# Hybrid Fourier and Hyena mixing block followed by a squared-ReLU MLP

A Trainium2 kernel in Tile, and a series of changes to it. Each change is traced through the code, then its result is given.

The kernel normalises and projects the tokens, mixes them with a Fourier path and a Hyena long-convolution path, projects the result and adds a residual, then applies a two-layer MLP. The projection and MLP products run on TensorE with each fp32 operand split into a high and a low float32r part, three matmuls per term in `mm3`. The MLP layers use seven block products, "m1" to "m7", whose operands are blocks or their sums and differences, such as those made by `combine`, `fc1_sums` and `sums`. Intermediate tensors pass through DRAM scratch such as `kd`, `bd`, `ad` and `x2d`, and SBUF pools made with `reuse_waits="tile"` take over bytes tile by tile. Data and slot dependencies are tracked automatically, and `behind` adds orders between chosen instructions.

## The inputs

The reference program's inputs, by name, type and shape:

~~~text
x: float32 [1, 2048, 1024]
g_mix: float32 [1, 1024]
w_in: float32 [1, 1024, 2048]
conv_w: float32 [1, 3, 1536]
conv_b: float32 [1, 1536]
filt_w0: float32 [1, 33, 64]
filt_b0: float32 [1, 64]
filt_w_inner: float32 [1, 2, 64, 64]
filt_b_inner: float32 [1, 2, 64]
filt_freq: float32 [1, 64]
filt_w_out: float32 [1, 64, 2048]
long_d: float32 [1, 2, 512]
g_fourier: float32 [1, 512]
g_hyena: float32 [1, 512]
w_out: float32 [1, 1024, 1024]
g_mlp: float32 [1, 1024]
w_fc1: float32 [1, 1024, 4096]
w_fc2: float32 [1, 4096, 1024]
g_final: float32 [1024]
~~~

## The kernel

This version passes the check below. Parts that the changes do not touch are left out, as marked.

~~~python
import math
from contextlib import ExitStack
import numpy as np
import concourse.bass as bass
import concourse.tile as tile
from concourse import mybir
from concourse._compat import with_exitstack
F32 = mybir.dt.float32
FR = mybir.dt.float32r
BF16 = mybir.dt.bfloat16
AF = mybir.ActivationFunctionType
ALU = mybir.AluOpType
EPS = 1e-5
MAX_DECAY = math.log(1e-2) / 0.3
MIN_DECAY = math.log(1e-2) / 1.5
TAU = 2.0 * math.pi
MAGIC = 1.5 * 2.0**23
TAU_PARTS = (6.28125, 0.0019350051879882812, 3.019916e-07)
PI_IN = 3.1415925
def _tables():
    f32, f64 = np.float32, np.float64
    tau = 2.0 * np.pi
    T = {}
# ... lines 24 to 83 left out
    FF = np.zeros((64, 2, 17, 2, 2, 64), f64)
# ... lines 85 to 89 left out
    R = np.zeros((2, 64, 128), f64)
# ... lines 91 to 108 left out
P = 128
NT = 16
ORDER = ("m1", "m2", "m6", "m5", "m7", "m3", "m4")
@with_exitstack
def hybrid_block(ctx: ExitStack, tc: tile.TileContext, A, out):
    nc = tc.nc
    DRAM, PSUM = bass.MemoryType.DRAM, bass.MemoryType.PSUM
    dram = ctx.enter_context(tc.tile_pool(name="dram", bufs=1, space=DRAM))
    def scratch(name, shape):
        return dram.tile(shape, F32, tag=name, name=name)
# ... lines 119 to 129 left out
    cpool = ctx.enter_context(tc.tile_pool(name="cpool", bufs=1))
    ps = ctx.enter_context(tc.tile_pool(name="ps", bufs=2, space=PSUM))
    banks = {"n": 0, "other": None, "stack": ctx.enter_context(ExitStack())}
    small = ctx.enter_context(tc.tile_pool(name="small", bufs=8))
    def pool(name, side="left"):
        return tc.tile_pool(name=name, bufs=1, side=side, reuse_waits="tile")
    def psum(name):
        banks["stack"].close()
        banks["other"] = banks["stack"].enter_context(tc.tile_pool(name=name, bufs=1, space=PSUM, reuse_waits="tile"))
        banks["two"] = name == "psd"
    def pa(nm):
        banks["n"] += 1
        pl, tag = (ps, "a") if banks["two"] or banks["n"] % 2 else (banks["other"], "b")
        return pl.tile([P, 512], F32, tag=tag, name=nm, bufs=4)
    def pair(nm):
        return banks["other"].tile([P, 2, 512], F32, tag="d", name=nm, bufs=2)
    psum("psb")
    def load(pl, tag, shape, src, bufs=1, queue=nc.sync):
        t = pl.tile(shape, F32, tag=tag, name=tag, bufs=bufs)
        queue.dma_start(t, src)
        return t
    ident = load(cpool, "ident", [P, P], A["ident"], 1, nc.scalar)
    gmix = load(cpool, "gmix", [P, 8], A["g_mix"], 1, nc.scalar)
    ones = cpool.tile([P, P], F32, tag="ones", name="ones")
    nc.vector.memset(ones, 1.0)
    def split(hi, lo, src, scale=None, eng=None):
        eng = eng or nc.vector
        if scale is None:
            return nc.scalar.copy(hi, src), eng.tensor_sub(lo, src, hi)
        if eng is nc.gpsimd:
            nc.scalar.mul(src, src, scale)
            return split(hi, lo, src, None, eng)
        return nc.scalar.mul(hi, src, scale), eng.scalar_tensor_tensor(out=lo, in0=src, scalar=scale, in1=hi, op0=ALU.mult, op1=ALU.subtract)
    def behind(later, first):
        order = mybir.DependencyInfo(mybir.DependencyClass.NoSync, mybir.DependencyReason.DATA)
        for x in later:
            tc.add_manual_dep(x.ins, first.ins.name, order, reason="queue order")
    def mm3(o, lh, ll, rh, rl, start, stop, more=False):
        a = nc.tensor.matmul(o, lhsT=lh, rhs=rh, start=start, stop=False, skip_group_check=more)
        nc.tensor.matmul(o, lhsT=lh, rhs=rl, start=False, stop=False, skip_group_check=more)
        return a, nc.tensor.matmul(o, lhsT=ll, rhs=rh, start=False, stop=stop, skip_group_check=more)
    def rsqrt(v, pl, nm, keep=None, s=None):
        r = pl.tile(list(v.shape), F32, tag=f"rc_{nm}", name=f"rc_{nm}")
        q = pl.tile(list(v.shape), F32, tag=f"nw_{nm}{keep or ''}", name=f"nw_{nm}", bufs=keep)
        if s is None:
            s = pl.tile(list(v.shape), F32, tag=f"sq_{nm}", name=f"sq_{nm}")
# ... lines 176 to 188 left out
    def rms(src, width, junk, nm, keep=None):
        ssq = small.tile([P, 1], F32, tag="ssq", name=f"ssq_{nm}")
        squared[:] = [nc.scalar.activation(junk, src, AF.Square, accum_out=ssq)]
        v = small.tile([P, 1], F32, tag="var", name=f"v_{nm}")
        nc.vector.tensor_scalar(out=v, in0=ssq, scalar1=1.0 / width, scalar2=EPS, op0=ALU.mult, op1=ALU.add)
        return rsqrt(v, small, "s", keep)
    def transposed(src, nm):
        for b in (0, 4):
            pt = pa(f"pt_{nm}")
            for k in range(4):
                nc.tensor.transpose(pt[:, 128 * k : 128 * k + 128], src[:, 128 * (b + k) : 128 * (b + k) + 128], ident)
            yield b, pt.rearrange("p (k t) -> p k t", k=4)
    x_t = A["x"].rearrange("(p t) d -> p t d", t=NT)
    def fourier_weights(wp):
# ... lines 203 to 207 left out
        for k in range(9):
            if k < 8:
# ... lines 210 to 213 left out
                wt[k] = wp.tile([P, 4, 128], F32, tag="wt", name="wt", bufs=2)
                nc.scalar.copy(wt[k], p.rearrange("p (c d) -> p c d", c=4))
            if k:
# ... lines 217 to 219 left out
                wr = wp.tile([P, 512], F32, tag="wr", name="wr", bufs=2)
# ... lines 221 to 223 left out
    def filter_hidden(fh):
        yield
        with tc.high_priority(offset=120):
            w0 = load(fh, "w0", [66, P], A["filt_w0"])
            wi = load(fh, "wi", [P, 2, P], A["filt_wi"])
            fb = fh.tile([P, 16], F32, tag="fb", name="fb")[:, 0:4]
            nc.sync.dma_start(fb, A["filt_bf"])
            first = load(fh, "feat", [66, 512], A["feat"][:, 0:512], 2)
        for half in range(2):
            cur = {}
            for layer in range(3):
                for q in (2 * half, 2 * half + 1):
# ... lines 236 to 239 left out
                    a = fh.tile([P, 512], F32, tag="arg", name="arg", bufs=2)
                    nc.vector.tensor_scalar(out=a, in0=p, scalar1=fb[:, layer : layer + 1], scalar2=fb[:, 3:4], op0=ALU.add, op1=ALU.mult)
                    n = fh.tile([P, 512], F32, tag="turn", name="turn")
# ... lines 243 to 247 left out
                    if layer < 2:
                        cur[q] = fh.tile([P, 512], F32, tag="hid", name="hid", bufs=2)
# ... lines 250 to 252 left out
                    emb = fh.tile([P, 512], F32, tag="emb", name="emb", bufs=2)
# ... lines 254 to 257 left out
    def weights_in(wp, sets, stage, fetch):
        w = {}
        for h, s in enumerate(sets):
            src = wfd if s < 0 else A["w_in"][:, (1536, 512, 1024)[s] : (1536, 512, 1024)[s] + 512]
            for k in range(8):
                hi, lo = (wp.tile([P, 512], FR, tag=f"{n}{h}{k}", name=f"{n}{h}{k}") for n in ("wh", "wl"))
# ... lines 264 to 266 left out
                if tag != "xt":
                    t = pl.tile([P, 512], F32, tag=tag, name="st", bufs=bufs)
                    loaded[:] = [nc.sync.dma_start(t, src[128 * k : 128 * k + 128, :])]
                elif k % 2 == 0:
                    two = pl.tile([P, 2, 512], F32, tag=tag, name="st2", bufs=bufs)
# ... lines 272 to 283 left out
    SINGLE = (1, 3, 5, 7)
    def doubled(i, q):
        both = kd[i // 2][i % 2].rearrange("h p s x -> h (p s) x")[:, :, 1024 * q : 1024 * q + 1024]
        behind([nc.sync.dma_start(both[1], both[0])], fetched[0])
    def project(ip, fx, cps, sets, uf):
# ... lines 289 to 291 left out
        def fetch(i):
            if uf is None and i < NT:
                t = order[i]
                xts[t] = fx.tile([P, 1024], F32, tag="xt", name="xt", bufs=2)
                for c in (slice(0, 512), slice(512, 1024)) if i == 0 else (slice(0, 1024),):
                    nc.sync.dma_start(xts[t][:, c], x_t[:, t, c])
        def norm(t, xt):
            junk = xt if t == 15 else ip.tile([P, 1024], BF16, tag="junk", name="junk")
# ... lines 300 to 302 left out
        def front(t):
            xh = ip.tile([P, 8, P], FR, tag="xh", name="xh", bufs=2)
            xl = ip.tile([P, 8, P], FR, tag="xl", name="xl", bufs=2)
            xc = ip.tile([P, 8, P], F32, tag="xc", name="xc", bufs=2)
            if uf is None:
                xt = xts[t]
                for b, pt in transposed(xt, "x"):
                    nc.scalar.copy(xc[:, b : b + 4], pt)
                    split(xh[:, b : b + 4], xl[:, b : b + 4], xc[:, b : b + 4])
                nc.sync.dma_start(xtd[t], xc)
                if t < 15:
                    norm(t, xt)
            else:
                nc.scalar.dma_start(xc, xtd[t])
                split(xh, xl, xc)
            return xh, xl
        def convolve(t, h, s, p, r):
            cp, cw = cps[h], cws[s]
            def term(j, tag, bufs):
                m = cp.tile([P, 512], F32, tag=f"{tag}_{h}", name=tag, bufs=bufs)
                nc.vector.scalar_tensor_tensor(out=m, in0=p, scalar=r, in1=cw[:, j, :], op0=ALU.mult, op1=ALU.mult)
                return m
            def neighbour(j, d):
                full = cp.tile([P, 512], F32, tag=f"m2_{h}", name="full")
                nc.scalar.mul(full, p, r)
                m = cp.tile([P, 512], F32, tag=f"nb{j}_{h}", name="nb")
# ... lines 329 to 337 left out
            def finish(acc, m, tt):
                nc.vector.tensor_add(acc, acc, m)
                gates.append(nc.sync.dma_start(gd[s][:, tt, :], acc))
# ... lines 341 to 367 left out
        for at, (i, h) in enumerate(parts):
            t = order[i]
            xh, xl = fronts[i]
            if w is None:
# ... lines 372 to 379 left out
                for j, n in enumerate(sets):
                    if n >= 0:
                        cws[n] = cps[j].tile([P, 4, 512], F32, tag=f"cw{j}", name=f"cw{j}")
# ... lines 383 to 402 left out
        if uf is not None:
            line.append(filled)
    def turned(dst, c, src):
        return nc.vector.transpose(dst.rearrange("p c f e -> p c e f")[:, 8 * c : 8 * c + 8], src)
    def ordered(x):
        if len(line) > 1:
            behind([x], line.pop())
        line.append(x)
        return x
    def fourier(fp, uf, e1f, ffs):
        groups = [(0,)] + [(f, f + 1) for f in range(1, 17, 2)]
        G = fp.tile([P, 128, 32, 2], F32, tag="Gf", name="Gf")
# ... lines 415 to 419 left out
        def rows(i):
            n, p = len(groups[i]), pa("pf2")
            neg = fp.tile([P, 2, P], F32, tag="neg", name="neg", bufs=2)[:, 0:n]
# ... lines 423 to 438 left out
            sb = fp.tile([P, 2, 2, 62], F32, tag="sb", name="sb", bufs=2)[:, 0:n]
            nc.scalar.copy(sb, v[:, :, 132:256].rearrange("p s (c j) -> p s c j", c=2))
            row = fp.tile([P, 2, 388], F32, tag="row", name="row", bufs=2)[:, 0:n]
            def part(c, w):
                return row[:, :, c : c + 2 * w].rearrange("p s (c j) -> p s c j", c=2)
# ... lines 444 to 452 left out
    def filters(ctx, tp, fp, gp, zp, zzs, norms, emb, wo, e1k, f2, dk8, tabs, fourier_steps):
        longd = fp.tile([P, 16], F32, tag="longd", name="longd")[:, 0:8]
# ... lines 455 to 457 left out
        class Unit:
            def __init__(self, i):
                self.i, self.ct, self.n = i, i // 2, i % 2
            def decay(self, k):
                if k < 2:
                    decs[k] = fp.tile([P, 8, 128], F32, tag="dec", name="dec", bufs=2)
                elif k == 2:
                    two = tp.tile([P, 2, 8, 128], F32, tag="dec2", name="dec2")
# ... lines 466 to 469 left out
            def generate(self, k):
                self.multiply(k, self.raw(k))
            def raw(self, k):
                if k == 0:
                    if self.i in (1, 3):
                        if self.i == 1:
                            both.append(zp.tile([P, 2, 8, 32, 16], F32, tag="zz", name="k"))
                        self.k = both[0][:, self.i // 2]
                    else:
                        self.k = (sp[0] if self.i == 5 else fp).tile([P, 8, 32, 16], F32, tag="kc" if self.i == 5 else "k", name="k", bufs=1 if self.i == 5 else 2)
                    self.acc = fp.tile([P, 4, 128], F32, tag="acc", name="acc", bufs=2)
# ... lines 481 to 491 left out
            def multiply(self, k, p, first=None):
                new = self.k.rearrange("p c l j -> p l c j")[:, 8 * k : 8 * k + 8]
                made = nc.vector.tensor_mul(new, p.rearrange("p q (l c j) -> p (q l) c j", l=4, c=8), decs[k].rearrange("p l (c j) -> p l c j", c=8))
                if first is not None:
                    behind([made], first)
                if self.n == 1 and self.i < 7:
                    for j in ((0,), (1,), (), (2, 3))[k]:
                        units[self.i + 1].decay(j)
                if k == 0:
                    zero, end = self.k[0:1, :, 0, :], self.k[32:33, :, 0, :]
                    lag0 = fp.tile([1, 128], F32, tag="lag0", name="lag0", bufs=2).rearrange("p (c j) -> p c j", c=8)
                    nc.scalar.copy(lag0, end)
                    nc.vector.tensor_add(zero, zero, lag0)
                    nc.vector.memset(end, 0.0)
                for q in range(2):
                    sq = self.acc if k == 0 and q == 0 else fp.tile([P, 4, 128], F32, tag="sqr", name="sqr", bufs=2)
                    a = nc.scalar.square(sq.rearrange("p l (c j) -> p l c j", c=8), new[:, 4 * q : 4 * q + 4])
                    if step < 4:
                        acts.append(a)
                    if sq is not self.acc:
                        nc.gpsimd.tensor_add(self.acc, self.acc, sq)
                if k == 3:
                    nc.gpsimd.tensor_add(self.acc[:, 0:2, :], self.acc[:, 0:2, :], self.acc[:, 2:4, :])
                    summed[:] = [nc.gpsimd.tensor_add(self.acc[:, 0, :], self.acc[:, 0, :], self.acc[:, 1, :])]
            def normalise(self):
                p = pa("psum_k")
                ordered(nc.tensor.matmul(p[:, 0:1], lhsT=self.acc[:, 0, :], rhs=ones[:, 0:1], start=True, stop=True))
                self.v = fp.tile([P, 1], F32, tag="vk", name="vk", bufs=2)
                nc.vector.tensor_scalar(out=self.v, in0=p[:, 0:1], scalar1=EPS, scalar2=None, op0=ALU.add)
                self.root = fp.tile([P, 1], F32, tag="sq_k", name="sq_k", bufs=2)
                nc.scalar.sqrt(self.root, self.v)
            def scales(self):
                v = self.v
                self.sc = rsqrt(v, fp, "k", 8, self.root)
                self.dk = fp.tile([P, 1], F32, tag="dk", name="dk", bufs=2)
                j = 4 * self.n + self.ct
                nc.vector.tensor_scalar(out=self.dk, in0=v, scalar1=self.sc, scalar2=longd[:, j : j + 1], op0=ALU.mult, op1=ALU.mult)
                if self.n:
                    both = fp.tile([P, 1], F32, tag="both", name="both", bufs=2)
                    nc.vector.tensor_scalar(out=both, in0=self.sc, scalar1=units[self.i - 1].sc, scalar2=None, op0=ALU.mult)
                    self.diag = fp.tile([P, 128], F32, tag="diag", name="diag")
# ... lines 533 to 542 left out
            def stage1(self, r):
                if r == 0:
                    self.G = (sp[0] if self.n else gp).tile([P, 64, 32, 2], F32, tag=f"Gk{self.n}", name="Gk")
# ... lines 546 to 558 left out
            def stage2(self, q):
# ... lines 560 to 562 left out
                if q % 2 == 0:
                    self.ks = sp[0].tile([P, 8, 128], F32, tag="ks", name="ks", bufs=3)
# ... lines 565 to 577 left out
        SOLO = 11
        FOURIER = (4, 4, 4, 4, 2, 1, 1, 1, 1, 2, 1)
        LOAD = {24: 0, 25: 1, 26: 2, 27: 3}
        SCALE = {33 + 2 * j + h: [(j, 2 * h), (j, 2 * h + 1)] for j in range(4) for h in range(2)}
        for step in range(44):
# ... lines 583 to 608 left out
            if step == 33:
                for j, tag in enumerate(("emb", "dec2")):
                    tabs.append(tp.tile([P, 16, P], F32, tag=tag, name="f2h"))
                    for f in range(0, 16, 8):
                        nc.sync.dma_start(tabs[j][:, f : f + 8], A["f2"][:, 16 * j + f : 16 * j + f + 8])
            if step in LOAD:
                ts = slice(4 * LOAD[step], 4 * LOAD[step] + 4)
                if not zzs:
                    zzs.append(zp.tile([P, NT, 512], F32, tag="zz", name="zz"))
# ... lines 618 to 622 left out
    def hyena(hp, wp, rp, zz, e1, b1, f2, a2, work):
        def big(nm):
            return (rp if nm == "W" else wp).tile([P, 64, 32, 2], F32, tag=nm, name=nm, bufs=1 if nm == "W" else 2)
        class Block:
# ... lines 627 to 630 left out
            def load(self):
                self.xg = hp.tile([P, NT, 128], F32, tag="xg", name="xg", bufs=2)
                nc.sync.dma_start(self.xg, gd[1 + self.n][:, :, self.cs])
            def spectrum(self, q):
                if self is blocks[7] and q > 3:
                    if q == 4:
                        self.room = rp.tile([P, 4, 2, 4, 128], F32, tag="W", name="ks4")
                    ks = self.room[:, q - 4]
                elif self is blocks[0] and q < 4:
                    if q == 0:
                        self.room = rp.tile([P, 4, 2, 4, 128], F32, tag="W", name="ks4")
                    ks = self.room[:, q]
                else:
                    ks = hp.tile([P, 2, 4, 128], F32, tag="ks", name="ks", bufs=4)
                src = kd[self.ct][self.n].rearrange("h p s x -> (h p) s x")[:, :, 512 * q : 512 * q + 512]
                with tc.high_priority(offset=4000) if self is blocks[0] and q < 4 else ExitStack():
                    fetched[:] = [nc.sync.dma_start(ks.rearrange("p s f c -> p s (f c)"), src)]
                if q == 0:
                    behind([nc.scalar.copy(ks[64:65, 0, 0, :], ks[64:65, 1, 0, :])], acts[-1])
                    for h in (0, 64):
                        behind([nc.gpsimd.memset(ks[h : h + 1, 1, 0, :], 0.0)], summed[0])
                return ks
            def first(self, c):
                if c == 0:
                    self.G = big("G")
                p = pa("pz1")
                lo = 128 * self.ct + 16 * c
                for sp in range(2):
                    nc.tensor.matmul(p[:, 256 * sp : 256 * sp + 256], lhsT=e1[:, sp, :], rhs=zz[:, :, lo : lo + 16], start=True, stop=True)
                turned(self.G, c, p.rearrange("p (l c e) -> p c e l", c=8, e=2))
            def second(self, q):
# ... lines 662 to 666 left out
                zs = hp.tile([P, 4, 128], F32, tag="zs", name="zs", bufs=4)
                nc.scalar.mul(zs[0:64], p3[64:128], -1.0)
                nc.scalar.copy(zs[64:128], p3[0:64])
                y = hp.tile([P, 4, 128], F32, tag="y", name="y", bufs=5)
# ... lines 671 to 674 left out
            def inverse(self, q):
                if q == 0:
                    self.V = big("V")
                p = pa("pv")
                for j in range(4):
                    nc.tensor.matmul(p[:, 128 * j : 128 * j + 128], lhsT=a2[:, 4 * q + j, :], rhs=self.y[q][:, j, :], start=True, stop=True)
                nc.scalar.copy(self.V[:, :, 4 * q : 4 * q + 4].rearrange("p c f e -> p f c e"), p.rearrange("p (f c e) -> p f c e", f=4, e=2))
            def turn(self, c):
                if c == 0:
                    self.W = big("G" if self is blocks[6] else "W")
                turned(self.W, c, self.V.rearrange("p c f e -> p c e f")[:, 8 * c : 8 * c + 8])
            def gate(self, q):
                p = pa("pb")
                for sp in range(2):
                    h = slice(64 * sp, 64 * sp + 64)
                    rows = self.W[:, :, 16 * sp + 4 * q : 16 * sp + 4 * q + 4].rearrange("p c l e -> p l c e")
                    nc.tensor.matmul(p[h], lhsT=b1[:, h], rhs=rows, start=True, stop=True)
                nc.vector.tensor_mul(
                    zz[:, 4 * q : 4 * q + 4, self.cs], p.rearrange("p (t c) -> p t c", t=4), self.xg[:, 4 * q : 4 * q + 4, :]
                )
        LAG = 3
        TURNS = ((0,), (1,), (2, 3), (4, 5), (6, 7))
        LAST = ((0,), (1, 2), (3, 4), (5, 6), (7,))
        FIRSTS = ((0, 1), (2, 3), (4,), (5,), (6,), (7,), (), ())
# ... lines 699 to 706 left out
        for i in range(8):
            cur, old, older, new = (blocks[j] if 0 <= j < 8 else None for j in (i, i - 1, i - 2, i + 1))
            for q in range(8):
# ... lines 710 to 723 left out
                if old and q == 3:
                    old.load()
                if i == 7:
                    if q == 1:
                        cur.ahead.update((k, cur.spectrum(k)) for k in range(2, 4))
                        ahead = work.ahead(hp, cur.y[0][:, 0, 0:1])
                        next(ahead)
                        cur.ahead.update((k, cur.spectrum(k)) for k in range(4, 8))
                    elif q == 5:
                        for k in range(4):
                            work.load(hp, k)
                    elif q == 7:
                        next(ahead)
                    elif q == 6:
                        cur.load()
                if new:
                    for c in FIRSTS[q]:
                        new.first(c)
                if 1 <= i < 5 and q % 2:
                    doubled(SINGLE[i - 1], q // 2)
        old, older = blocks[7], blocks[6]
        for q in range(8 - LAG, 8):
            old.inverse(q)
        for k in range(0, 4):
            work.weights(hp, k)
        for q in range(4):
            older.gate(q)
        next(ahead)
        for c in range(8):
            old.turn(c)
        for q in (0, 2):
            next(ahead)
            old.gate(q)
            old.gate(q + 1)
            if q == 0:
                work.norms(hp)
        for k in range(4, 8):
            work.weights(hp, k)
    class Out:
        def __init__(self, wp, zp, zz, gy):
            self.wp, self.zp, self.zz, self.gy, self.w, self.begun = wp, zp, zz, gy, [], {}
            self.raw, self.r = {}, {}
        def load(self, hp, k):
            self.raw[k] = hp.tile([P, 2, 4, 128], F32, tag="ks", name="ost", bufs=4).rearrange("p s f c -> p (s f c)")
            nc.sync.dma_start(self.raw[k], A["w_out"][128 * k : 128 * k + 128, :])
        def weights(self, hp, k):
            if k not in self.raw:
                self.load(hp, k)
            if k % 2 == 0:
                n = "GVGV"[k // 2]
                self.pair = self.wp.tile([P, 32, 128], F32, tag=n, name=n, bufs=2).bitcast(FR).rearrange("p (n f) c -> p n (f c)", n=4)
            hi, lo = (self.pair[:, 2 * (k % 2) + j, :] for j in range(2))
            split(hi, lo, self.raw[k], self.gy[:, k : k + 1], nc.gpsimd if k in (2, 3) else None)
            self.w.append((hi, lo))
        def fourier_rows(self, t, pl, tag, bufs, late=None):
            yf = pl.tile([P, 4, P], F32, tag=tag, name="yf", bufs=bufs)
            if late is not None:
                nc.scalar.copy(yf[:, 0, 0:1], late)
            src = yfd.rearrange("(b q) f c -> q f b c", b=2)
            dst = yf.rearrange("p (b n) c -> p b (n c)", b=2)
            nc.sync.dma_start(dst[0:64], src[:, t, :, 0:256])
            fetched[:] = [nc.sync.dma_start(dst[64:128], src[:, 16 - t, :, 132:388] if t else src[:, 16, :, 0:256])]
            return yf.rearrange("p n c -> p (n c)")
        def parts(self, yn, yh, yl, t=0):
            pt = pa("pt_y")
            for k in range(4):
# ... lines 790 to 792 left out
        def norms(self, hp):
            for t in tokens[0:2]:
                junk = hp.tile([P, 512], BF16, tag="yjunk", name="yjunk")
                self.r[t] = rms(self.zz[:, t, :], 512, junk, "h")
        def multiply(self, p, parts, g, h):
            cols = slice(512 * h, 512 * h + 512)
            for k in range(4):
                w = self.w[4 * g + k]
                mm3(p, parts[0][:, k, :], parts[1][:, k, :], w[0][:, cols], w[1][:, cols], g == 0 and k == 0, g == 1 and k == 3)
        def ahead(self, hp, late):
# ... lines 803 to 806 left out
            for y in rows:
                junk = hp.tile([P, 512], BF16, tag="yjunk", name="yjunk")
                nc.scalar.mul(y, y, rms(y, 512, junk, "f"))
            yield
            for t, yn in zip(tokens, rows):
                fronts.append(self.parts(yn, *(hp.tile([P, 4, P], F32, tag="y", name=n, bufs=5).bitcast(FR) for n in ("yh", "yl")), t))
# ... lines 813 to 819 left out
    def project_out(op, work, rp, b):
# ... lines 821 to 836 left out
        ):
            op.tile(shape, dt, tag=tag, name=tag, bufs=bufs)
        def front(t):
            r = []
            for g in range(2):
                if g == 0 and t in work.begun:
                    r.append(None)
                    continue
                y = work.zz[:, t, :] if g else work.fourier_rows(t, op, "oyf", 2)
                yn = op.tile([P, 512], F32, tag="oyn", name="oyn", bufs=2)
                yh, yl = (op.tile([P, 4, P], FR, tag=n, name=n, bufs=4) for n in ("oyh", "oyl"))
                nc.scalar.mul(yn, y, work.r[t] if g and t in work.r else rms(y, 512, yn, "fh"[g]))
                r.append(work.parts(yn, yh, yl, 0 if g else t))
            return r
        def back(t, f, z):
            xt = op.tile([P, 1024], F32, tag="oxt", name="oxt", bufs=2)
            nc.sync.dma_start(xt, x_t[:, t, :])
            x2 = op.tile([P, 1024], F32, tag="ox2", name="ox2", bufs=2)
            for h in range(2):
                if f:
                    p = pa("po")
                    work.multiply(p, f, 0, h)
                else:
                    p = work.begun[t][h]
                cols = slice(512 * h, 512 * h + 512)
                work.multiply(p, z, 1, h)
                nc.vector.tensor_add(x2[:, cols], p, xt[:, cols])
            nc.sync.dma_start(x2d[:, t, :], x2)
            return x2
        def rows_up(x2, wait=()):
            hm = op.tile([P, 1024], F32, tag="hm", name="hm")
            r = rms(x2, 1024, hm, "m")
            nc.vector.scalar_tensor_tensor(out=hm, in0=x2, scalar=r, in1=gml, op0=ALU.mult, op1=ALU.mult)
            for t in wait:
                nc.scalar.copy(t[:, 0:4:2, 0:1], hm[:, 0:2].rearrange("p (k f) -> p k f", k=2))
            dst = op.tile([P, 8, P], F32, tag="raw", name="raw", bufs=3)
            for b, pt in transposed(hm, "m"):
                nc.scalar.copy(dst[:, b : b + 4], pt)
            return dst
        def combine(blk, j, left, right):
            b11, b21, b12, b22 = left[:, 0:4], left[:, 4:8], right[:, 0:4], right[:, 4:8]
            t1, t2, t3, t4 = (op.tile([P, 4, P], F32, tag="tb", name=n, bufs=4) for n in ("t1", "t2", "t3", "t4"))
            eng = nc.vector if 4 * blk + j == 7 else nc.gpsimd
            eng.tensor_sub(t1, b12, b11)
            eng.tensor_sub(t2, b22, t1)
            eng.tensor_sub(t3, b22, b12)
            eng.tensor_sub(t4, b21, t2)
            for n, src in {"m1": b11, "m2": b21, "m3": b22, "m4": t4, "m5": t1, "m6": t2, "m7": t3}.items():
                nc.sync.dma_start(bd[blk][n][:, :, 128 * j : 128 * j + 128], src)
        fronts, old, left = [front(t) for t in tokens[0:3]], None, None
        early = {}
        for i in range(NT + 1):
            if i == 11:
                wa, wb = fc1_weights(rp, 0, 0, old[:, 0:1])
                a11, a12 = wa[:, 0:4], wa[:, 4:8]
                sums = [op.tile([P, 4, P], F32, tag=f"es{j}", name=f"es{j}") for j in range(2)] + [a11, a12]
                for n, src in (("m1", a11), ("m2", a12), ("m5", sums[0]), ("m6", sums[1])):
                    if n == "m5":
                        fc1_sums(nc.gpsimd, wa, wb, sums)
                    early[n] = [op.tile([P, 4, P], FR, tag=f"ea{h}{n}", name=f"ea{h}{n}") for h in "hl"]
                    split(*early[n], src, None, nc.gpsimd)
            if i == 15:
                zf = work.zp.tile([P, NT, 512], FR, tag="zz", name="zf")
# ... lines 900 to 904 left out
            else:
# ... lines 906 to 908 left out
                following = fc1_weights(rp, 1, 1)
                ahead = {}
                for n, tag, src in (("m1", "oyn", following[0][:, 0:4]), ("m2", "oyf", following[0][:, 4:8])):
                    ahead[n] = [op.tile([P, 4, P], FR, tag=tag, name=f"eb{h}{n}", bufs=2) for h in "hl"]
                    split(*ahead[n], src)
                for n, tag in (("m5", "G"), ("m6", "V"), ("m3", "G"), ("m7", "V")):
                    t = work.wp.tile([P, 32, 128], F32, tag=tag, name=f"b{n}", bufs=2).bitcast(FR).rearrange("p (n f) c -> p n (f c)", n=8)
                    b[n] = t[:, 0:4], t[:, 4:8]
                for n in ("m5", "m6", "m7", "m3"):
                    fc1_load(b, 0, n)
            if 2 <= i < NT - 1:
                fronts.append(front(tokens[i + 1]))
            if i == 1:
                gml = load(op, "gml", [P, 1024], A["g_mlp"].broadcast_to([P, 1024]))
            if old is not None:
                up = rows_up(old, [b[n][0] for n in ("m5", "m6", "m7")] if i == NT else ())
                if i % 2:
                    left = up
                else:
                    with tc.high_priority(offset=450 if i == NT else 0):
                        combine(*divmod((i - 1) // 2, 4), left, up)
            old = x2
        with tc.high_priority(offset=500):
            for n in ("m5", "m6"):
                fc1_split(b, n)
        begun += [pa(f"p1{n}") for n in "vum"]
        for p, n in zip(begun[3:], ("m1", "m2")):
            fc1_product(p, ahead[n], b[n], True)
        fc1_product(begun[2], early["m5"], b["m5"], True)
        m1, c = (t.rearrange("p k f -> p (k f)") for t in sums[0:2])
        nc.scalar.copy(m1, begun[0])
        fc1_activate(c, begun[1], m1, nc.scalar, 0, "m1")
        fc1_product(begun[0], early["m6"], b["m6"], False)
        return (wa, wb), following, begun
    w1v = A["w_fc1"].rearrange("(k p) f -> p k f", p=P)
    def fc1_weights(rp, f, pair, late=None):
        r = []
        for j, i in enumerate((f, f + 16)):
            t = rp[:, 2 * pair + j, :].rearrange("p (k f) -> p k f", k=8)
            if late is not None:
                nc.scalar.copy(t[:, 0, 0:1], late)
            behind([nc.sync.dma_start(t, w1v[:, :, 128 * i : 128 * i + 128])], fetched[0])
            r.append(t)
        return r
    def fc1_load(b, blk, n):
        nc.sync.dma_start(b[n][1].bitcast(F32), bd[blk][n])
    def fc1_split(b, n, eng=None):
        hi, lo = b[n]
        return [split(hi[:, k], lo[:, k], lo[:, k].bitcast(F32), None, eng) for k in (slice(0, 2), slice(2, 4))]
    def fc1_tokens(b, blk, n):
        fc1_load(b, blk, n)
        return fc1_split(b, n)
    def fc1_product(p, a, b, start):
        for k in range(4):
            mm3(p, a[0][:, k, :], a[1][:, k, :], b[0][:, k, :], b[1][:, k, :], start and k == 0, k == 3, not start)
    def fc1_sums(eng, wa, wb, s):
        a11, a12, a21, a22 = wa[:, 0:4], wa[:, 4:8], wb[:, 0:4], wb[:, 4:8]
        eng.tensor_add(s[0], a21, a22)
        eng.tensor_sub(s[1], s[0], a11)
        eng.tensor_sub(s[2], a11, a21)
        return eng.tensor_sub(s[3], a12, s[1])
    read = {}
    def fc1_activate(c, p, other, queue, f, n):
        if other is None:
            read["ACT"] = nc.scalar.activation(c, p, AF.Relu)
        else:
            read["DVE"] = nc.vector.tensor_add(c, p, other)
        if f < 31:
            if other is not None:
                nc.scalar.activation(c, c, AF.Relu)
            nc.scalar.square(c, c)
        else:
            nc.vector.scalar_tensor_tensor(out=c, in0=c, scalar=0.0, in1=c, op0=ALU.max, op1=ALU.mult)
        if n:
            fc1_store(c, queue, f, n)
    def fc1_store(c, queue, f, n):
        blk, f = divmod(f, 16)
        queue.dma_start(ad[blk][n][f], c)
    w2v = A["w_fc2"].rearrange("(f p) d -> p f d", p=P)
    left, right = slice(0, 512), slice(512, 1024)
    def fc2_rows(blk, n, g):
        f, f2 = slice(2 * g, 2 * g + 2), slice(2 * g + 16, 2 * g + 18)
        b = {
# ... lines 992 to 1000 left out
    def fc2_product(p, j, a, b, start):
        tk = slice(128 * j, 128 * j + 128)
        for g in range(2):
            mm3(p, a[0][:, g, tk], a[1][:, g, tk], b[0][:, g, :], b[1][:, g, :], start and g == 0, g == 1, not start)
    def fc1(mp, rp, zp, b, first, following, begun):
        def weights(wa, wb, step):
            a = {}
            a11, a12, a22 = wa[:, 0:4], wa[:, 4:8], wb[:, 4:8]
            def put(n, src, eng=None):
                a[n] = [mp.tile([P, 4, P], FR, tag=f"a{h}", name=f"a{h}{n}", bufs=9) for h in "hl"]
                parts[step, n] = split(*a[n], src, None, eng)
            if step == 0:
                s = None, None, a11, a12
            else:
                if step > 1:
                    put("m1", a11)
                    put("m2", a12, nc.gpsimd)
                s = [mp.tile([P, 4, P], F32, tag="sa", name=f"s{j}", bufs=4) for j in range(4)]
                end = fc1_sums(nc.gpsimd, wa, wb, s)
                put("m6", s[1])
                put("m5", s[0], nc.gpsimd)
                if step == 1:
                    behind([end], parts[1, "m5"][1])
            put("m7", s[2])
            put("m3", s[3], nc.gpsimd)
            put("m4", a22, nc.gpsimd if step else None)
            if step == 1:
                behind([parts[1, n][0] for n in ("m3", "m4")], tokens["m4"][1][0])
            return a
        parts, tokens, late = {}, {}, []
        def keep(p, nm):
            t = mp.tile([P, 512], F32, tag="keep", name=nm, bufs=4)
            with tc.high_priority(offset=100):
                read["ACT"] = nc.scalar.copy(t, p)
            return t
        def refill():
            for n in late:
                for cast, low in fc1_tokens(b, 1, n):
                    behind([cast], read["ACT"])
                    behind([low], read["DVE"])
            late.clear()
        def activate(f, half, h, p, other):
            c = mp.tile([P, 512], F32, tag="c", name="c", bufs=11)
            n = {(0, 0): "m1", (1, 0): "m2", (1, 1): "m4"}.get((half, h))
            fc1_activate(c, p, other, nc.sync if f < 30 else nc.scalar, f, n)
            acts[f, half, h] = c
        def sums(f):
            a11, a12, a21, a22 = (acts.pop((f, *k)) for k in ((0, 0), (1, 0), (0, 1), (1, 1)))
            s1, s2, s4 = (mp.tile([P, 512], F32, tag="c", name=n, bufs=11) for n in ("s1", "s2", "s4"))
            nc.vector.tensor_add(s1, a21, a22)
            nc.vector.tensor_sub(s2, s1, a11)
            nc.vector.tensor_sub(a21, a11, a21)
            nc.vector.tensor_sub(s4, a12, s2)
            for n, t in (("m6", s2), ("m5", s1), ("m3", s4), ("m7", a21)):
                fc1_store(t, nc.sync if f < 30 else nc.scalar, f, n)
        acts = {}
        mp.tile([P, 512], F32, tag="c", name="c", bufs=11)
        mp.tile([P, 512], F32, tag="keep", name="keep", bufs=4)
        for h in "hl":
            mp.tile([P, 4, P], FR, tag=f"a{h}", name=f"a{h}", bufs=9)
        mp.tile([P, 4, P], F32, tag="sa", name="sa", bufs=4)
        b["m4"] = [mp.tile([P, 4, 512], FR, tag=f"b{h}m4", name=f"b{h}m4") for h in "hl"]
        with tc.high_priority(offset=700):
            fc1_load(b, 0, "m4")
            old, nxt = None, weights(*first, 0)
        with tc.high_priority(offset=200):
            for n in ("m7", "m4", "m3"):
                tokens[n] = fc1_split(b, n)
            for j in range(2):
                behind([tokens["m7"][0][j]], parts[0, "m7"][j])
        acts[0, 0, 0] = mp.tile([P, 512], F32, tag="c", name="c0", bufs=11)
        nc.sync.dma_start(acts[0, 0, 0], ad[0]["m1"][0])
        for i in range(33):
            def use(p, a, n, start, step):
                if n in a:
                    fc1_product(p, a[n], b[n], start)
                if step == 15:
                    late.append(n)
            if i < 32:
                a = nxt
                if i < 31:
                    nxt = weights(*(fc1_weights(rp, (i + 1) % 16, 1 - i % 2) if i else following), i + 1)
                pu, pm = (pa("p1u"), pa("p1m")) if i > 1 else begun[3 * i : 3 * i + 2]
                use(pu, a, "m1", True, i)
                if i:
                    m1 = keep(pu, "km1")
                refill()
            if old:
                use(old["u"], old["a"], "m4", False, i - 1)
                activate(i - 1, 1, 0, old["u"], None)
                refill()
            if i < 32:
                use(pm, a, "m2", True, i)
                if i:
                    activate(i, 0, 0, pm, m1)
                refill()
            if old:
                use(old["v"], old["a"], "m3", False, i - 1)
                activate(i - 1, 0, 1, old["v"], old["u2"])
                refill()
                sums(i - 1)
            if i < 32:
                use(pu, a, "m6", False, i)
                with tc.high_priority(offset=0 if i else 400):
                    u2 = keep(pu, "ku2")
                refill()
                pv = pa("p1v") if i else begun[2]
                use(pv, a, "m5", True, i)
                use(pu, a, "m7", False, i)
                u3 = keep(pu, "ku3")
                activate(i, 1, 1, pv, u3)
                refill()
                old = {"u": pu, "v": pv, "a": a, "u2": u2}
        zf = zp.tile([P, 8, 2, 512], FR, tag="zz", name="zf")
        fc2_begun = {}
# ... lines 1116 to 1126 left out
    def fc2(mp, blk, gfin, begun):
# ... lines 1128 to 1141 left out
        def fetch(k):
            if k < len(steps) and not (begun and k < 2):
                g, n, e = steps[k]
                raws[k] = [load(mp, tag, [P, 2, 512], v, bufs) for (tag, bufs), v in zip((("ra", 10), ("rb", 11)), fc2_rows(blk, n, 2 * g + e))]
        def prepare(k):
            if k in raws:
                parts[k] = []
                for side, t in zip("ab", raws.pop(k)):
                    hl = [mp.tile([P, 2, 512], FR, tag="q", name=f"q{side}{h}{steps[k][1]}", bufs=16) for h in "hl"]
                    split(*hl, t)
                    parts[k].append(hl)
        def residual(t0):
            for t in range(t0, t0 + 4):
                acc[t] = load(mp, "acc", [P, 1024], x2d[:, 8 * blk + t, :], 12)
        junk = mp.tile([P, 1024], BF16, tag="mjunk", name="mjunk")
# ... lines 1157 to 1162 left out
        def squares(i, c):
            s = small.tile([P, 1], F32, tag="ssq", name="ssq_l")
# ... lines 1165 to 1167 left out
        def finish_last(i, s, first=None):
            v = small.tile([P, 1], F32, tag="var", name="v_l")
# ... lines 1170 to 1174 left out
            for c, queue in ((right, nc.scalar), (left, nc.sync)):
# ... lines 1176 to 1180 left out
                queue.dma_start(out_t[:, 8 * blk + i, c], t)
        def use(k, j):
            g, n, e = steps[k]
            bank, start, (rows, cols) = todo[n]
            if k in parts:
                if start and e == 0:
                    held[bank, j] = pa(f"p2{bank}")
                fc2_product(held[bank, j], j, *parts[k], start and e == 0)
            else:
                held[bank, j] = begun[n][j]
            if e == 0:
                return
            i = j + 4 * rows
            t = acc[i][:, 512 * cols : 512 * cols + 512]
            added = nc.vector.tensor_add(t, t, held[bank, j])
            if g == 3 and blk == 1 and i in (6, 7):
                if n == "m7":
                    ssq[i] = squares(i, right)
                elif n == "m4":
                    if i == 7:
                        finish_last(6, ssq.pop("left"), added)
                    ssq["left"] = squares(i, left)
                    if i == 7:
                        finish_last(7, ssq.pop("left"))
            elif g == 3 and n in ("m3", "m4"):
                finish(i)
        AHEAD = 8
# ... lines 1208 to 1231 left out
    def run(*steps):
        live = list(steps)
        while live:
            live = [g for g in live if next(g, live) is not live]
    fxs = ctx.enter_context(ExitStack())
    fx = fxs.enter_context(pool("fx"))
    with pool("ip") as ip, pool("cp1") as cp1:
        with pool("cp0", "right") as cp0:
            run(project(ip, fx, (cp0, cp1), (1, 2), None), filter_hidden(cp0), fourier_weights(cp0))
            cp0.tile([P, 8], F32, tag="edge", name="edge")
        zstack, tabs, early = (ctx.enter_context(ExitStack()) for _ in range(3))
        zp = zstack.enter_context(pool("zp", "right"))
        uf = zp.tile([P, NT, 512], F32, tag="zz", name="uf")
        zp.tile([P, 8], F32, tag="edge", name="edge")
# ... lines 1246 to 1263 left out
        def tables():
            yield
            yield
            with tc.issue_after(loaded[0].ins):
                got.extend(load(cpool, n, [P, w], A[n]) for n, w in (("e1f", P), ("e1k", 64), ("turn", P)))
                got.append(load(cpool, "gy", [P, 8], A["g_y"]))
                got.append(cpool.tile([8, 128], F32, tag="dk8", name="dk8"))
                for n in range(2):
                    nc.sync.dma_start(got[-1][4 * n : 4 * n + 4, :], A["long_d"].rearrange("a (c n) j -> n (a c) j", n=2)[n])
                f2, emb = (tp.tile([P, 32, w], F32, tag=n, name=n) for w, n in ((P, "f2"), (64, "emb")))
# ... lines 1274 to 1283 left out
            for f in (1, 5, 9, 11, 13, 15):
# ... lines 1285 to 1289 left out
                t = fx.tile([P, n, 2, P], F32, tag="xt" if n > 2 else "st", name="ff", bufs=6 - n)
# ... lines 1291 to 1298 left out
    norms = early.enter_context(pool("norms", "right")).tile([P, 4, 128], F32, tag="norms", name="norms")
# ... lines 1300 to 1314 left out
    with pool("raws") as rp:
        with pool("wts") as wp:
# ... lines 1317 to 1320 left out
            raws = rp.tile([P, 32, 128], F32, tag="W", name="W").rearrange("p (n f) c -> p n (f c)", n=4)
# ... lines 1322 to 1327 left out
    with pool("fc2") as mp:
        mp.tile([P, 2, 512], F32, tag="ra", name="ra", bufs=10)
        mp.tile([P, 2, 512], F32, tag="rb", name="rb", bufs=11)
        mp.tile([P, 2, 512], FR, tag="q", name="q", bufs=16)
        mp.tile([P, 1024], BF16, tag="mjunk", name="mjunk")
        mp.tile([P, 1024], F32, tag="gfin", name="gfin")
        mp.tile([P, 1024], F32, tag="acc", name="acc", bufs=12)
# ... lines 1335 to 1337 left out
def kernel(**inputs):
# ... lines 1339 to 1366 left out
    for name, a in arrays.items():
        a = np.ascontiguousarray(a)
        feed[f"in_{name}"] = a
        A[name] = nc.dram_tensor(f"in_{name}", a.shape, mybir.dt.from_np(a.dtype), kind="ExternalInput").ap()
    out = nc.dram_tensor("out_0", (2048, 1024), F32, kind="ExternalOutput").ap()
# ... lines 1372 to 1376 left out
~~~

## The check

Each version is built for the chip and then run in the instruction-level simulator with its race detector on. The run must end, and the outputs must be finite and agree with the reference within bounds. A version can fail by a data race (a PSUM bank conflict among them), a semaphore race, a deadlock, NaN or inf, wrong values, a read of memory that it has not written, or a refusal by the build. The simulator fills memory that was never written with NaN and refuses most reads of bytes that still belong to an earlier tile. Tile gives a tile its slot at its first write; tiles of one tag take their slots in the order in which the code first writes them, while other ready work may be reordered; a deadlock over slots is found when the kernel is built.

## Change 1, to the kernel above

~~~diff
--- before.py
+++ after.py
@@ -861,7 +861,7 @@
                 cols = slice(512 * h, 512 * h + 512)
                 work.multiply(p, z, 1, h)
                 nc.vector.tensor_add(x2[:, cols], p, xt[:, cols])
-            nc.sync.dma_start(x2d[:, t, :], x2)
+            kept[:] = [nc.sync.dma_start(x2d[:, t, :], x2)]
             return x2
         def rows_up(x2, wait=()):
             hm = op.tile([P, 1024], F32, tag="hm", name="hm")
@@ -877,12 +877,9 @@
             b11, b21, b12, b22 = left[:, 0:4], left[:, 4:8], right[:, 0:4], right[:, 4:8]
             t1, t2, t3, t4 = (op.tile([P, 4, P], F32, tag="tb", name=n, bufs=4) for n in ("t1", "t2", "t3", "t4"))
             eng = nc.vector if 4 * blk + j == 7 else nc.gpsimd
-            eng.tensor_sub(t1, b12, b11)
-            eng.tensor_sub(t2, b22, t1)
-            eng.tensor_sub(t3, b22, b12)
-            eng.tensor_sub(t4, b21, t2)
+            subs[:] = [eng.tensor_sub(*x) for x in ((t1, b12, b11), (t2, b22, t1), (t3, b22, b12), (t4, b21, t2))]
             for n, src in {"m1": b11, "m2": b21, "m3": b22, "m4": t4, "m5": t1, "m6": t2, "m7": t3}.items():
-                nc.sync.dma_start(bd[blk][n][:, :, 128 * j : 128 * j + 128], src)
+                kept.append(nc.sync.dma_start(bd[blk][n][:, :, 128 * j : 128 * j + 128], src))
         fronts, old, left = [front(t) for t in tokens[0:3]], None, None
         early = {}
         for i in range(NT + 1):
@@ -914,8 +911,7 @@
                 for n, tag in (("m5", "G"), ("m6", "V"), ("m3", "G"), ("m7", "V")):
                     t = work.wp.tile([P, 32, 128], F32, tag=tag, name=f"b{n}", bufs=2).bitcast(FR).rearrange("p (n f) c -> p n (f c)", n=8)
                     b[n] = t[:, 0:4], t[:, 4:8]
-                for n in ("m5", "m6", "m7", "m3"):
-                    fc1_load(b, 0, n)
+                loads = [fc1_load(b, 0, n) for n in ("m5", "m6", "m7", "m3")]
             if 2 <= i < NT - 1:
                 fronts.append(front(tokens[i + 1]))
             if i == 1:
@@ -931,6 +927,7 @@
         with tc.high_priority(offset=500):
             for n in ("m5", "m6"):
                 fc1_split(b, n)
+        behind(kept, loads[-1])
         begun += [pa(f"p1{n}") for n in "vum"]
         for p, n in zip(begun[3:], ("m1", "m2")):
             fc1_product(p, ahead[n], b[n], True)
@@ -951,7 +948,7 @@
             r.append(t)
         return r
     def fc1_load(b, blk, n):
-        nc.sync.dma_start(b[n][1].bitcast(F32), bd[blk][n])
+        return nc.sync.dma_start(b[n][1].bitcast(F32), bd[blk][n])
     def fc1_split(b, n, eng=None):
         hi, lo = b[n]
         return [split(hi[:, k], lo[:, k], lo[:, k].bitcast(F32), None, eng) for k in (slice(0, 2), slice(2, 4))]
@@ -967,7 +964,7 @@
         eng.tensor_sub(s[1], s[0], a11)
         eng.tensor_sub(s[2], a11, a21)
         return eng.tensor_sub(s[3], a12, s[1])
-    read = {}
+    read, kept, subs = {}, [], []
     def fc1_activate(c, p, other, queue, f, n):
         if other is None:
             read["ACT"] = nc.scalar.activation(c, p, AF.Relu)
@@ -1021,11 +1018,12 @@
                 put("m5", s[0], nc.gpsimd)
                 if step == 1:
                     behind([end], parts[1, "m5"][1])
-            put("m7", s[2])
+            put("m7", s[2], None if step else nc.gpsimd)
             put("m3", s[3], nc.gpsimd)
             put("m4", a22, nc.gpsimd if step else None)
             if step == 1:
-                behind([parts[1, n][0] for n in ("m3", "m4")], tokens["m4"][1][0])
+                behind([parts[1, n][0] for n in ("m7", "m3", "m4")], tokens["m4"][1][0])
+                behind([tokens["m4"][0][j] for j in range(2)], parts[1, "m6"][0])
             return a
         parts, tokens, late = {}, {}, []
         def keep(p, nm):
@@ -1064,10 +1062,14 @@
             fc1_load(b, 0, "m4")
             old, nxt = None, weights(*first, 0)
         with tc.high_priority(offset=200):
-            for n in ("m7", "m4", "m3"):
+            for n in ("m7", "m3", "m4"):
                 tokens[n] = fc1_split(b, n)
-            for j in range(2):
-                behind([tokens["m7"][0][j]], parts[0, "m7"][j])
+        behind([parts[0, "m7"][0]], tokens["m7"][1][0])
+        behind([tokens["m3"][0][0]], parts[0, "m7"][0])
+        behind(subs, tokens["m7"][1][1])
+        behind([tokens["m3"][0][1]], subs[-1])
+        behind([parts[0, "m3"][0]], tokens["m3"][1][0])
+        behind([tokens["m4"][0][0]], parts[0, "m3"][0])
         acts[0, 0, 0] = mp.tile([P, 512], F32, tag="c", name="c0", bufs=11)
         nc.sync.dma_start(acts[0, 0, 0], ad[0]["m1"][0])
         for i in range(33):
@@ -1076,6 +1078,10 @@
                     fc1_product(p, a[n], b[n], start)
                 if step == 15:
                     late.append(n)
+            def complete(old):
+                use(old["u"], old["a"], "m4", False, i - 1)
+                activate(i - 1, 1, 0, old["u"], None)
+                refill()
             if i < 32:
                 a = nxt
                 if i < 31:
@@ -1085,10 +1091,8 @@
                 if i:
                     m1 = keep(pu, "km1")
                 refill()
-            if old:
-                use(old["u"], old["a"], "m4", False, i - 1)
-                activate(i - 1, 1, 0, old["u"], None)
-                refill()
+            if old and i > 1:
+                complete(old)
             if i < 32:
                 use(pm, a, "m2", True, i)
                 if i:
@@ -1098,7 +1102,8 @@
                 use(old["v"], old["a"], "m3", False, i - 1)
                 activate(i - 1, 0, 1, old["v"], old["u2"])
                 refill()
-                sums(i - 1)
+                if i > 1:
+                    sums(i - 1)
             if i < 32:
                 use(pu, a, "m6", False, i)
                 with tc.high_priority(offset=0 if i else 400):
@@ -1106,6 +1111,9 @@
                 refill()
                 pv = pa("p1v") if i else begun[2]
                 use(pv, a, "m5", True, i)
+                if i == 1:
+                    complete(old)
+                    sums(0)
                 use(pu, a, "m7", False, i)
                 u3 = keep(pu, "ku3")
                 activate(i, 1, 1, pv, u3)
~~~

The change reorders the first token and weight splits, holds back the `kept` stores and `subs`, and runs step 0's "m4" product later, inside step 1. Two things are to be checked: whether the new orders among `subs`, `tokens` and `parts` form no cycle with slot waits, and whether `old["u"]` keeps its bank and partial sum until `complete(old)` and `sums(0)` run.

`subs` and the eight stores in `kept`, all in `project_out`, now follow `tokens["m7"][1][1]` and the "m3" load. Those two use `work.wp` tiles and `bd[0]`; `kept` holds the last `x2d` store and seven stores into `bd[1]`. No new order puts an `op` instruction behind an `mp` one, so waits for `op` bytes all point forward. In `mp` the "ah" tiles of steps 0 and 1 are first written m7, m3, m4, then m6, m5, m7, m3, m4: eight tiles, nine slots. The orders run token m7, weight m7, token m3, weight m3, token m4, and step 1's m6 also precedes the first half of token m4. That fits the sequence, so no circle forms.

A `pa` tile is 512 fp32, one whole bank, held until its last reader. Step 0's `old["u"]` is `begun[0]`; step 1 uses `begun[3]`, `begun[4]` and a new "p1v". When "p1v" is first written, only `begun[0]` and `begun[3]` of the five `begun` tiles still have uses ahead, and each tag has four slots, so "p1v" need not wait for `begun[0]`. No `first_mm` reaches that bank, so the "m4" product, with `start` False, adds to the partial sum. At `i == 1`, `complete(old)` supplies `acts[0, 1, 0]`, the last of the four entries `sums(0)` pops.

Verdict: it passes the check.

Result: the version passed the check.

## Change 2, on top of change 1

~~~diff
--- before.py
+++ after.py
@@ -881,7 +881,7 @@
             for n, src in {"m1": b11, "m2": b21, "m3": b22, "m4": t4, "m5": t1, "m6": t2, "m7": t3}.items():
                 kept.append(nc.sync.dma_start(bd[blk][n][:, :, 128 * j : 128 * j + 128], src))
         fronts, old, left = [front(t) for t in tokens[0:3]], None, None
-        early = {}
+        early, loads = {}, []
         for i in range(NT + 1):
             if i == 11:
                 wa, wb = fc1_weights(rp, 0, 0, old[:, 0:1])
@@ -911,7 +911,8 @@
                 for n, tag in (("m5", "G"), ("m6", "V"), ("m3", "G"), ("m7", "V")):
                     t = work.wp.tile([P, 32, 128], F32, tag=tag, name=f"b{n}", bufs=2).bitcast(FR).rearrange("p (n f) c -> p n (f c)", n=8)
                     b[n] = t[:, 0:4], t[:, 4:8]
-                loads = [fc1_load(b, 0, n) for n in ("m5", "m6", "m7", "m3")]
+                for n in ("m5", "m6", "m7"):
+                    loads.append(fc1_load(b, 0, n))
             if 2 <= i < NT - 1:
                 fronts.append(front(tokens[i + 1]))
             if i == 1:
~~~

The change starts `loads` as an empty list and fills it in the last pass of `project_out` with the loads of "m5", "m6" and "m7". Two things are to be checked: whether the stores in `kept` can follow the "m7" load, now `loads[-1]`, without a cycle, and whether `b["m3"][1]` is written from `bd[0]["m3"]` before `fc1_split` reads it.

The "m7" load reads `bd[0]["m7"]`, filled by the four combines of block 0, and writes a tag "V" tile of `work.wp`. `kept` holds the last `x2d` store and the seven stores of the final combine into `bd[1]`. The load needs none of these eight, so they can follow `loads[-1]` without a circle.

`b["m3"]` is two halves of one tag "G" tile: `t[:, 0:4]` high, `t[:, 4:8]` low. In the version it starts from, `fc1_load` filled the low half. The new tuple ends at "m7", `fc1` loads "m4" for block 0, and `refill` loads block 1, each operand after its step 15 product. The first instruction on the tile is therefore the split's `nc.scalar.copy(hi, src)`, with `lo[:, k].bitcast(F32)` as its source.

That write to the high half takes the slot. "G" has two slots, earlier held by the two "G" weight pairs of `Out.weights`; "m5" takes one and "m3" the other. The copy reads low bytes that still belong to the earlier pair. A chip would multiply stale `w_out` parts.

Verdict: it reads memory that it has not written, or goes out of bounds.

Result: the version read memory that it had not written, or went out of bounds.

~~~text
RuntimeError: Attempt to read data for sbuf tensor bm3_10371 (id: 1447) accessed memory that's potentially conflicting with
  - G_8189 (line 774, id: 1014)
~~~

## Change 3, on top of change 1

~~~diff
--- before.py
+++ after.py
@@ -164,6 +164,9 @@
         order = mybir.DependencyInfo(mybir.DependencyClass.NoSync, mybir.DependencyReason.DATA)
         for x in later:
             tc.add_manual_dep(x.ins, first.ins.name, order, reason="queue order")
+    def chain(*xs):
+        for first, x in zip(xs, xs[1:]):
+            behind([x], first)
     def mm3(o, lh, ll, rh, rl, start, stop, more=False):
         a = nc.tensor.matmul(o, lhsT=lh, rhs=rh, start=start, stop=False, skip_group_check=more)
         nc.tensor.matmul(o, lhsT=lh, rhs=rl, start=False, stop=False, skip_group_check=more)
@@ -730,24 +733,25 @@
                         next(ahead)
                         cur.ahead.update((k, cur.spectrum(k)) for k in range(4, 8))
                     elif q == 5:
+                        next(ahead)
                         for k in range(4):
                             work.load(hp, k)
-                    elif q == 7:
-                        next(ahead)
                     elif q == 6:
                         cur.load()
                 if new:
                     for c in FIRSTS[q]:
                         new.first(c)
-                if 1 <= i < 5 and q % 2:
+                if i in (1, 2) and q % 2:
                     doubled(SINGLE[i - 1], q // 2)
         old, older = blocks[7], blocks[6]
         for q in range(8 - LAG, 8):
             old.inverse(q)
-        for k in range(0, 4):
+        for k in range(0, 2):
             work.weights(hp, k)
         for q in range(4):
             older.gate(q)
+        for k in range(2, 4):
+            work.weights(hp, k)
         next(ahead)
         for c in range(8):
             old.turn(c)
@@ -773,7 +777,7 @@
                 n = "GVGV"[k // 2]
                 self.pair = self.wp.tile([P, 32, 128], F32, tag=n, name=n, bufs=2).bitcast(FR).rearrange("p (n f) c -> p n (f c)", n=4)
             hi, lo = (self.pair[:, 2 * (k % 2) + j, :] for j in range(2))
-            split(hi, lo, self.raw[k], self.gy[:, k : k + 1], nc.gpsimd if k in (2, 3) else None)
+            split(hi, lo, self.raw[k], self.gy[:, k : k + 1])
             self.w.append((hi, lo))
         def fourier_rows(self, t, pl, tag, bufs, late=None):
             yf = pl.tile([P, 4, P], F32, tag=tag, name="yf", bufs=bufs)
@@ -871,7 +875,7 @@
                 nc.scalar.copy(t[:, 0:4:2, 0:1], hm[:, 0:2].rearrange("p (k f) -> p k f", k=2))
             dst = op.tile([P, 8, P], F32, tag="raw", name="raw", bufs=3)
             for b, pt in transposed(hm, "m"):
-                nc.scalar.copy(dst[:, b : b + 4], pt)
+                turned_up[:] = [nc.scalar.copy(dst[:, b : b + 4], pt)]
             return dst
         def combine(blk, j, left, right):
             b11, b21, b12, b22 = left[:, 0:4], left[:, 4:8], right[:, 0:4], right[:, 4:8]
@@ -911,13 +915,13 @@
                 for n, tag in (("m5", "G"), ("m6", "V"), ("m3", "G"), ("m7", "V")):
                     t = work.wp.tile([P, 32, 128], F32, tag=tag, name=f"b{n}", bufs=2).bitcast(FR).rearrange("p (n f) c -> p n (f c)", n=8)
                     b[n] = t[:, 0:4], t[:, 4:8]
-                loads = [fc1_load(b, 0, n) for n in ("m5", "m6", "m7", "m3")]
+                loads = [fc1_load(b, 0, n) for n in ("m6", "m5", "m7", "m3")]
             if 2 <= i < NT - 1:
                 fronts.append(front(tokens[i + 1]))
             if i == 1:
                 gml = load(op, "gml", [P, 1024], A["g_mlp"].broadcast_to([P, 1024]))
             if old is not None:
-                up = rows_up(old, [b[n][0] for n in ("m5", "m6", "m7")] if i == NT else ())
+                up = rows_up(old, [b[n][0] for n in ("m6", "m5", "m7")] if i == NT else ())
                 if i % 2:
                     left = up
                 else:
@@ -925,17 +929,17 @@
                         combine(*divmod((i - 1) // 2, 4), left, up)
             old = x2
         with tc.high_priority(offset=500):
-            for n in ("m5", "m6"):
+            for n in ("m6", "m5"):
                 fc1_split(b, n)
         behind(kept, loads[-1])
         begun += [pa(f"p1{n}") for n in "vum"]
         for p, n in zip(begun[3:], ("m1", "m2")):
             fc1_product(p, ahead[n], b[n], True)
-        fc1_product(begun[2], early["m5"], b["m5"], True)
         m1, c = (t.rearrange("p k f -> p (k f)") for t in sums[0:2])
         nc.scalar.copy(m1, begun[0])
         fc1_activate(c, begun[1], m1, nc.scalar, 0, "m1")
         fc1_product(begun[0], early["m6"], b["m6"], False)
+        fc1_product(begun[2], early["m5"], b["m5"], True)
         return (wa, wb), following, begun
     w1v = A["w_fc1"].rearrange("(k p) f -> p k f", p=P)
     def fc1_weights(rp, f, pair, late=None):
@@ -964,7 +968,7 @@
         eng.tensor_sub(s[1], s[0], a11)
         eng.tensor_sub(s[2], a11, a21)
         return eng.tensor_sub(s[3], a12, s[1])
-    read, kept, subs = {}, [], []
+    read, kept, subs, turned_up = {}, [], [], []
     def fc1_activate(c, p, other, queue, f, n):
         if other is None:
             read["ACT"] = nc.scalar.activation(c, p, AF.Relu)
@@ -1023,7 +1027,7 @@
             put("m4", a22, nc.gpsimd if step else None)
             if step == 1:
                 behind([parts[1, n][0] for n in ("m7", "m3", "m4")], tokens["m4"][1][0])
-                behind([tokens["m4"][0][j] for j in range(2)], parts[1, "m6"][0])
+                behind([half[0] for half in tokens["m4"]], parts[1, "m6"][0])
             return a
         parts, tokens, late = {}, {}, []
         def keep(p, nm):
@@ -1064,12 +1068,11 @@
         with tc.high_priority(offset=200):
             for n in ("m7", "m3", "m4"):
                 tokens[n] = fc1_split(b, n)
-        behind([parts[0, "m7"][0]], tokens["m7"][1][0])
-        behind([tokens["m3"][0][0]], parts[0, "m7"][0])
-        behind(subs, tokens["m7"][1][1])
-        behind([tokens["m3"][0][1]], subs[-1])
-        behind([parts[0, "m3"][0]], tokens["m3"][1][0])
-        behind([tokens["m4"][0][0]], parts[0, "m3"][0])
+        (k0, d0), (k1, d1) = tokens["m7"]
+        (k2, d2), (k3, d3) = tokens["m3"]
+        (k4, d4), (k5, d5) = tokens["m4"]
+        chain(turned_up[0], k0, k1, parts[0, "m7"][0], k2, k3, parts[0, "m3"][0], k4, k5)
+        chain(d0, d1, *subs, d2, d3, d4, d5)
         acts[0, 0, 0] = mp.tile([P, 512], F32, tag="c", name="c0", bufs=11)
         nc.sync.dma_start(acts[0, 0, 0], ad[0]["m1"][0])
         for i in range(33):
~~~

The change shifts late `hyena` work, limits the `doubled` calls to two blocks, swaps "m5" with "m6", and orders the first `fc1` splits with `chain`. Two things are to be checked: whether both halves of every `kd` tensor are written before `spectrum` reads them, and whether the two chains form no cycle with the data dependencies and slot waits.

`spectrum` reads `kd[self.ct][self.n]` as "(h p) s x": 2 × 64 = 128 rows, 512 columns of x for each of eight q. For the units in `SINGLE = (1, 3, 5, 7)` the printed lines write the rows of h = 1 in `doubled`, which copies `both[0]` into `both[1]`, 1024 columns a call. The old test `1 <= i < 5` made four calls for each of four units. `i in (1, 2)` picks `SINGLE[0]` and `SINGLE[1]`, units 1 and 3: eight calls, into `kd[0][1]` and `kd[1][1]`.

Unit 5 is `kd[5 // 2][5 % 2]`, that is `kd[2][1]`, and unit 7 is `kd[3][1]`; both lose that copy. The block with ct 2 and n 1 then loads 64 unwritten rows of 128, which the simulator holds as NaN. A chip would use whatever HBM held.

The chains close no circle: `subs` follow `d1`, which needs `k1`, `k0` and `turned_up[0]`, and none of these needs `parts` or `subs`. The build ends, and the run meets the NaN in `hyena`.

Verdict: it produces NaN or inf.

Result: the version produced NaN or inf.

~~~text
NonfiniteError: spec21_65 has 65536 nan elements, 50%
~~~
